# A change to a kernel

A Trainium2 kernel in Tile for eight cores. Each change is traced through the code before it is run; then its result is given, and at the end why.

## The inputs

From the reference program:

~~~python
D_MODEL = 1024
BATCH = 1
SEQ = 4096
DEPTH = 1
CHUNK = 64
N_MIXERS = 2
N_POOL_LAYERS = (DEPTH + N_MIXERS - 1) // N_MIXERS
N_GLA_LAYERS = DEPTH // N_MIXERS
POOL_WIDTH = D_MODEL
POOL_WINDOWS = (2, 4, 8, 16)
POOL_GROUPS = len(POOL_WINDOWS)
POOL_GROUP_DIM = POOL_WIDTH // POOL_GROUPS
GLA_HEADS = 4
GLA_KEY_WIDTH = D_MODEL // 2
GLA_VALUE_WIDTH = D_MODEL
GLA_HEAD_K = GLA_KEY_WIDTH // GLA_HEADS
GLA_HEAD_V = GLA_VALUE_WIDTH // GLA_HEADS
GLA_GATE_RANK = 16
GLA_GATE_NORMALIZER = 16.0
GLA_IN_WIDTH = 2 * GLA_KEY_WIDTH + 2 * GLA_VALUE_WIDTH + GLA_GATE_RANK
RMS_EPS = 1e-6
kernel_name = "hybrid_pool_gla_streaming_trunk"
_drawn_inputs = setup_float32
def setup_float32(seed: int = 0) -> dict:
    key = jax.random.key(0)
    ks = jax.random.split(key, 16)
    nrm = jax.random.normal
    f32 = jnp.float32
    NP, NG = N_POOL_LAYERS, N_GLA_LAYERS
    return {
        "x": nrm(ks[0], (BATCH, SEQ, D_MODEL), f32),
        "norm_w": 1.0 + 0.02 * nrm(ks[1], (DEPTH, D_MODEL), f32),
        "pool_in_w": nrm(ks[2], (NP, D_MODEL, 2 * POOL_WIDTH), f32) * D_MODEL ** -0.5,
        "pool_group_w": nrm(ks[3], (NP, POOL_GROUPS, POOL_GROUP_DIM, POOL_GROUP_DIM), f32) * POOL_GROUP_DIM ** -0.5,
        "pool_group_b": 0.02 * nrm(ks[4], (NP, POOL_GROUPS, POOL_GROUP_DIM), f32),
        "pool_scale": 1.0 + 0.1 * nrm(ks[5], (NP, POOL_WIDTH), f32),
        "pool_out_w": nrm(ks[6], (NP, POOL_WIDTH, D_MODEL), f32) * POOL_WIDTH ** -0.5,
        "gla_in_w": nrm(ks[7], (NG, D_MODEL, GLA_IN_WIDTH), f32) * D_MODEL ** -0.5,
        "gla_gk_w": nrm(ks[8], (NG, GLA_GATE_RANK, GLA_KEY_WIDTH), f32) * GLA_GATE_RANK ** -0.5,
        "gla_gk_b": 0.02 * nrm(ks[9], (NG, GLA_KEY_WIDTH), f32),
        "gla_head_norm_w": 1.0 + 0.02 * nrm(ks[10], (NG, GLA_HEAD_V), f32),
        "gla_out_w": nrm(ks[11], (NG, GLA_VALUE_WIDTH, D_MODEL), f32) * GLA_VALUE_WIDTH ** -0.5,
        "final_norm_w": 1.0 + 0.02 * nrm(ks[12], (D_MODEL,), f32),
    }
def setup_float32(seed=0):
    import zlib
    import numpy as np
    out = dict(_drawn_inputs(seed))
    spreads = {}
    factors = {'norm_w': 3.958, 'pool_group_b': 5.392, 'final_norm_w': 2.888}
    for name, (base, spread) in spreads.items():
        noise = np.random.default_rng([zlib.crc32(name.encode()), seed]).standard_normal(out[name].shape)
        drawn = base * np.exp(spread * noise) if base else spread * noise
        out[name] = __import__('jax').numpy.asarray(drawn.astype(out[name].dtype))
    for name, factor in factors.items():
        out[name] = (out[name] * factor).astype(out[name].dtype)
    return out
def setup_inputs():
    return {k: jnp.asarray(v).astype(jnp.bfloat16) for k, v in setup_float32(0).items()}
~~~

## The kernel

This version passes the check below.

~~~python
import numpy as np
import concourse.bass as bass
from concourse import masks, mybir
from concourse.libnrt import ArmIdentity
from concourse.replica_groups import get_dma_mask_from_physical
F32 = mybir.dt.float32
BF16 = mybir.dt.bfloat16
ACT = mybir.ActivationFunctionType
ALU = mybir.AluOpType
ENG = mybir.EngineType
WINDOWS = (2, 4, 8, 16)
EPS = 1e-6
HALO = 16
ROWS = 512
D = 1024
N_ARM = 128
LINKS = (0, 3, 1, 2)
ORDER = (6, 7, 4, 5, 2, 3, 0, 1)
def input_shard_spec():
    return {"x": (None, ("core_a", "core_b", "hbm"), None)}
def core_table():
    t = np.zeros((8, 130), np.float32)
    for c in range(8):
        t[c, 0] = 0.0 if c == 0 else 1.0
        for g, w in enumerate(WINDOWS):
            for s in range(16):
                t[c, 1 + g * 16 + s] = w / min(s + 1, w) if c == 0 else 1.0
    t[:, 65:129] = 1.0 - t[:, 1:65]
    t[:, 129] = t[:, 1] - 1.0
    return t
def mask_between(src, dst):
    return get_dma_mask_from_physical(src.rid * 8 + src.pnc, dst.rid * 8 + dst.pnc)
def kernel(tc, ins, outs):
    nc = tc.nc
    xr = ins["x"].rearrange("b (t p) d -> (b t) p d", p=128)
    dst = outs[0].rearrange("b (r t p) d -> t p (b r) d", t=4, p=128)
    in_rows = ins["pool_in_w"].rearrange("n d c -> (n d) c")
    in_w = ins["pool_in_w"].rearrange("n (k p) c -> p (n k) c", p=128)
    out_w = ins["pool_out_w"].rearrange("n (k p) c -> p (n k) c", p=128)
    g_w = ins["pool_group_w"].rearrange("n g (k p) c -> p (n g) k c", p=128)
    table = nc.inline_tensor(core_table(), name="core_table")
    where = {a.logical: a.pa for a in (ArmIdentity(k, n=N_ARM) for k in range(N_ARM))}
    with (
        tc.tile_pool(name="const", bufs=1) as cp,
        tc.tile_pool(name="work", bufs=2) as wp,
        tc.tile_pool(name="small", bufs=6) as sp,
        tc.psum_pool(name="pmm", bufs=8) as pmm,
        tc.manual_schedule(engines={ENG.PE, ENG.Activation, ENG.DVE, ENG.Pool, ENG.SP}),
    ):
        recv = cp.tile([128, 4, 7, D], BF16, name="recv")
        wf = cp.tile([128, 8, D], BF16, name="wf")
        xs = [cp.tile([128, D], BF16, name=f"x{t}") for t in range(4)]
        xh = cp.tile([HALO, D], BF16, name="xh")
        idb = cp.tile([128, 128], BF16, name="idb")
        zero = cp.tile([128, 512], BF16, name="zero")
        wg = cp.tile([128, 8, D], BF16, name="wg")
        wo = cp.tile([128, 8, D], BF16, name="wo")
        hal = wo[:HALO]
        ws = cp.tile([128, D], BF16, name="ws")
        mine = cp.tile([128, D], BF16, name="mine")
        gw = cp.tile([128, 4, 2, 256], BF16, name="gw")
        nwr = cp.tile([8, 128], BF16, name="nwr")
        gbr = cp.tile([16, 128], BF16, name="gbr")
        nw = cp.tile([128, 8], F32, name="nw")
        gbc = cp.tile([128, 16], F32, name="gbc")
        gb, sc = gbc[:, 0:8], gbc[:, 8:16]
        tab = cp.tile([128, 130], F32, name="tab")
        btab = cp.tile([128, 6, 16], F32, name="btab")
        srow = cp.tile([1, D], BF16, name="srow")
        gbs = cp.tile([128, 8], F32, name="gbs")
        fw = cp.tile([128, D], BF16, name="fw")
        fws = cp.tile([128, 512], BF16, name="fws")
        x3s = cp.tile([128, 2, 512], BF16, name="x3s")
        both = cp.tile([128, 64], F32, name="both")
        mhalf = cp.tile([128, 1], F32, name="mhalf")
        hT = cp.tile([128, 8, HALO + ROWS], BF16, name="hT")
        sg = cp.tile([128, 8, ROWS], BF16, name="sg")
        v = cp.tile([128, 8, 2 * HALO + ROWS], BF16, name="v")
        os_ = [cp.tile([128, D], BF16, name=f"o{t}") for t in range(4)]
        with tc.collective(
            replica_groups=[list(range(8))], shared_outs=[recv[:], wf[:], hal], sems=22
        ) as cc:
            nc.vector.memset(zero[:], 0.0)
            ones = sp.tile([1, 128], BF16, name="ones")
            warm = sp.tile([128, 1], BF16, name="warm")
            nc.sync.dma_start(out=xs[0][:], in_=xr[0])
            nc.scalar.dma_start(out=srow[:], in_=ins["pool_scale"][:])
            nc.scalar.activation(warm[:], zero[:, 0:1], ACT.Silu)
            nc.sync.dma_start(out=xs[1][:], in_=xr[1])
            nc.scalar.dma_start(out=nwr[:], in_=ins["norm_w"].rearrange("n (k p) -> (n k) p", p=128))
            nc.sync.dma_start(out=wg[:, :, 0:256], in_=in_w[:, :, D : D + 256])
            nc.sync.dma_start(out=xs[2][:], in_=xr[2])
            nc.sync.dma_start(out=xs[3][128 - HALO :, :], in_=xr[3, 128 - HALO :, :])
            pid = nc.sync.partition_id()
            nc.sync.dma_start(out=ws[:], in_=in_rows[bass.ds(pid * 128, 128), 0:D])
            nc.sync.dma_start(out=gw[:], in_=g_w)
            nc.sync.dma_start(out=wg[:, :, 256:512], in_=in_w[:, :, D + 256 : D + 512])
            nc.sync.dma_start(out=xs[3][: 128 - HALO, :], in_=xr[3, : 128 - HALO, :])
            for a in (512, 768):
                nc.sync.dma_start(out=wg[:, :, a : a + 256], in_=in_w[:, :, D + a : D + a + 256])
            nc.sync.dma_start(out=gbr[0:8, :], in_=ins["pool_group_b"].rearrange("n g (k p) -> (n g k) p", p=128))
            nc.sync.dma_start(out=gbr[8:16, :], in_=ins["pool_scale"].rearrange("n (k p) -> (n k) p", p=128))
            nc.sync.dma_start(out=tab[:], in_=table[bass.ds(pid, 1), :].to_broadcast([128, 130]))
            masks.make_identity(nc, idb[:])
            nc.gpsimd.memset(mhalf[:], -0.5)
            nc.gpsimd.tensor_tensor(both[:], idb[:, 0:64], idb[:, 64:128], ALU.add)
            ppid = nc.gpsimd.partition_id()
            nc.vector.memset(ones[:], 1.0)
            nc.vector.memset(v[:, :, 0 : 2 * HALO], 0.0)
            pw = pmm.tile([128, 512], F32, name="pm")
            def spin(n):
                for _ in range(n):
                    nc.tensor.matmul(pw[:], zero[:, 0:128], zero[:], start=True, stop=True)
            spin(8)
            pv = pmm.tile([128, 512], F32, name="pm")[:].bitcast(BF16).rearrange("p (k n) -> p k n", n=128)
            nc.tensor.transpose(pv[:, 0, 0:8], nwr[:], idb[:8, :8])
            spin(2)
            def divide_scale(banks):
                scb = wp.tile([128, D], F32, name="h")
                for g in range(4):
                    src = banks[g // 2][:, g % 2 * 256 : g % 2 * 256 + 256]
                    nc.scalar.activation(scb[:, g * 256 : (g + 1) * 256], src, ACT.Copy, scale=1.0 / WINDOWS[g])
                return scb
            def bias_table():
                pb = narrow()
                nc.tensor.transpose(pb[:, 0, 0:16], gbr[:], idb[:16, :16])
                nc.vector.tensor_copy(gbc[:], pb[:, 0, 0:16])
                nc.vector.tensor_tensor(gbs[:], gb, sc, ALU.mult)
                for m in range(2, 8):
                    nc.vector.tensor_scalar(
                        btab[:, m - 2], tab[:, 65 + m // 2 * 16 : 81 + m // 2 * 16], gbs[:, m : m + 1], None, ALU.mult
                    )
            def stats(src, n, split):
                ss = sp.tile([128, 2], F32, name="ss")
                ms = sp.tile([128, 1], F32, name="ms")
                junk = wp.tile([128, D], BF16, name="junk")
                if split:
                    junk2 = wp.tile([128, 512], BF16, name="junk2")
                    nc.scalar.activation(
                        junk[:n, 0:512], src[:n, 0:512], ACT.Square, scale=1.0 / 32.0, accum_out=ss[:n, 0:1]
                    )
                    nc.vector.scalar_tensor_tensor(
                        junk2[:n],
                        src[:n, 512:],
                        1.0 / 1024.0,
                        src[:n, 512:],
                        ALU.mult,
                        ALU.mult,
                        accum_out=ss[:n, 1:2],
                    )
                    nc.vector.scalar_tensor_tensor(ms[:n], ss[:n, 0:1], EPS, ss[:n, 1:2], ALU.add, ALU.add)
                else:
                    nc.scalar.activation(junk[:n], src[:n], ACT.Square, scale=1.0 / 32.0, accum_out=ss[:n, 0:1])
                    nc.vector.tensor_scalar(ms[:n], ss[:n, 0:1], EPS, None, ALU.add)
                rs = sp.tile([128, 1], F32, name="rs")
                nc.gpsimd.tensor_tensor(rs[:n], ms[:n], mhalf[:n], ALU.pow)
                return rs
            def normalize(src, rs, n, mask):
                xn = wp.tile([128, D], BF16, name="xn")
                if mask is None:
                    nc.vector.tensor_scalar(xn[:n], src[:n], rs[:n], None, ALU.mult)
                else:
                    nc.vector.tensor_scalar(xn[:n], src[:n], rs[:n], mask[:n], ALU.mult, ALU.mult)
                return xn
            def narrow():
                bank = pmm.tile([128, 512], F32, name="pm")
                return bank[:].bitcast(BF16).rearrange("p (k n) -> p k n", n=128)
            def turn(src, n, other=range(5, 8)):
                parts = (narrow(), narrow())
                for k in range(8):
                    nc.tensor.transpose(parts[k in other][:, k, :n], src[:n, k * 128 : (k + 1) * 128], idb[:n, :n])
                return parts
            def evacuate(pt, n, col, scalar=range(5, 8), vector=((0, 5),)):
                for k in scalar:
                    nc.scalar.activation(
                        hT[:, k, col : col + n], pt[k in scalar][:, k, :n], ACT.Copy, scale=nw[:, k : k + 1]
                    )
                for a, b in vector:
                    nc.vector.tensor_tensor(
                        hT[:, a:b, col : col + n],
                        pt[0][:, a:b, :n],
                        nw[:, a:b].unsqueeze(2).to_broadcast([128, b - a, n]),
                        ALU.mult,
                    )
            def gate(m, c0, n):
                pg = pmm.tile([128, 512], F32, name="pm")
                for k in range(8):
                    nc.tensor.matmul(
                        pg[:, :n],
                        wg[:, k, m * 128 : (m + 1) * 128],
                        hT[:, k, HALO + c0 : HALO + c0 + n],
                        start=k == 0,
                        stop=k == 7,
                    )
                nc.scalar.activation(sg[:, m, c0 : c0 + n], pg[:, :n], ACT.Silu)
            def fold_transpose():
                pt = turn(ws, 128, range(4, 8))
                wsT = wp.tile([128, 8, 128], BF16, name="wsT", bufs=1)
                nc.vector.tensor_copy(wsT[:, 0:4], pt[0][:, 0:4])
                nc.scalar.activation(wsT[:, 4:8], pt[1][:, 4:8], ACT.Copy)
                return wsT
            def fold_multiply(wsT, scb):
                for h in range(2):
                    pf = pmm.tile([128, 512], F32, name="pm")
                    for gg in range(2):
                        g = 2 * h + gg
                        for k in range(2):
                            nc.tensor.matmul(
                                pf[:, gg * 256 : (gg + 1) * 256],
                                wsT[:, 2 * g + k, :],
                                gw[:, g, k, :],
                                start=k == 0,
                                stop=k == 1,
                            )
                    cols = slice(h * 512, (h + 1) * 512)
                    nc.vector.tensor_tensor(mine[:, cols], pf[:], scb[:, cols], ALU.mult)
                inc = cc.remote_dma_broadcast_einops(wf[:], mine[:], remote_sem=cc.sems[1], repeat="R p f -> S p R f")
                cc.wait_inc(cc.sems[1], inc, acquire=[wf[:]])
            def give_halo():
                return cc.remote_dma_broadcast_einops(
                    hal, xs[3][128 - HALO :, :], remote_sem=cc.sems[0], repeat="R p f -> S p R f"
                )
            def take_halo():
                cc.wait_inc(cc.sems[0], halo_inc, acquire=[hal])
                nc.gpsimd.tensor_copy(xh[:].unsqueeze(1), hal[:, bass.ds((ppid + 7) % 8, 1), :])
            def load_rest():
                for a in (4, 0):
                    nc.scalar.dma_start(out=wo[:, a : a + 4, :], in_=out_w[:, a : a + 4, :])
                nc.scalar.dma_start(out=fw[:], in_=ins["final_norm_w"][:].unsqueeze(0).to_broadcast([128, D]))
                for i in range(2):
                    ps, cs = slice(64 * i, 64 * i + 64), slice(512 * i, 512 * i + 512)
                    nc.scalar.dma_start(out=x3s[ps], in_=xr[3, :, cs].rearrange("(s p) c -> p s c", s=2))
                    nc.scalar.dma_start(
                        out=fws[ps], in_=ins["final_norm_w"][cs].unsqueeze(0).to_broadcast([64, 512])
                    )
            sums, ys, zs, waiting, late = [], [], [], [], []
            def flush():
                while waiting:
                    waiting.pop(0)()
            def values(t, part, after=None):
                s0, s1 = t * 128, (t + 1) * 128
                b0 = 2 * HALO + s0
                if part == 0:
                    sums.append(wp.tile([128, 8, HALO + 128], F32, name="su"))
                    ys.append(wp.tile([128, 8, 128], BF16, name="y"))
                    zs.append(wp.tile([128, 8, 128], BF16, name="z"))
                su, y, z = sums[t], ys[t], zs[t]
                for p in range(2 * part, 2 * part + 2):
                    pair = ORDER[2 * p : 2 * p + 2]
                    g, w = pair[0] // 2, WINDOWS[pair[0] // 2]
                    ms = slice(pair[0], pair[1] + 1)
                    e0, e1 = (HALO - w if t == 0 else HALO + s0), HALO + s1
                    c0, c1 = HALO + e0, HALO + e1
                    for m in pair:
                        pv = pmm.tile([128, 512], F32, name="pm")
                        for k in range(8):
                            nc.tensor.matmul(
                                pv[:, : e1 - e0],
                                wf[:, k, m * 128 : (m + 1) * 128],
                                hT[:, k, e0:e1],
                                start=k == 0,
                                stop=k == 7,
                            )
                        nc.scalar.activation(v[:, m, c0:c1], pv[:, : e1 - e0], ACT.Copy)
                        if g:
                            nc.vector.tensor_tensor_scan(
                                su[:, m, HALO - (c1 - c0 - 128) :],
                                v[:, m, c0:c1],
                                v[:, m, c0 - w : c1 - w],
                                gbs[:, m : m + 1] if t == 0 else sums[t - 1][:, m, HALO + 127 : HALO + 128],
                                ALU.add,
                                ALU.subtract,
                            )
                        else:
                            nc.vector.scalar_tensor_tensor(
                                z[:, m, :],
                                v[:, m, b0 - 1 : c1 - 1],
                                gbs[:, m : m + 1],
                                v[:, m, b0:c1],
                                ALU.add,
                                ALU.subtract,
                            )
                        if waiting:
                            waiting.pop(0)()
                    def mix(g=g, w=w, ms=ms, c1=c1):
                        if t == 0 and g:
                            first = su[:, ms, HALO : 2 * HALO]
                            fix = tab[:, 1 + g * 16 : 17 + g * 16].unsqueeze(1).to_broadcast([128, 2, 16])
                            nc.vector.tensor_tensor(first, first, fix, ALU.mult)
                            nc.vector.tensor_tensor(first, first, btab[:, ms.start - 2 : ms.stop - 2], ALU.add)
                        elif t == 0:
                            nc.vector.scalar_tensor_tensor(
                                z[:, ms, 0:1], v[:, ms, b0 : b0 + 1], tab[:, 129:130], z[:, ms, 0:1], ALU.mult, ALU.add
                            )
                        if g:
                            nc.vector.scalar_tensor_tensor(
                                z[:, ms, :], v[:, ms, b0:c1], -float(w), su[:, ms, HALO:], ALU.mult, ALU.add
                            )
                    def product(ms=ms):
                        nc.vector.tensor_tensor(y[:, ms, :], z[:, ms, :], sg[:, ms, s0:s1], ALU.mult)
                    waiting.append(mix)
                    (waiting if t < 3 else late).append(product)
                    if after is not None:
                        after[p - 2 * part]()
            state = {}
            def project(t):
                po = [pmm.tile([128, 512], F32, name="pm") for _ in range(2)]
                h = wp.tile([128, D], F32, name="h")
                hf = wp.tile([128, D], BF16, name="xn")
                for part in (range(6), range(6, 8)):
                    for q in range(2):
                        qs = slice(q * 512, (q + 1) * 512)
                        for i in part:
                            k = ORDER[i]
                            nc.tensor.matmul(po[q][:], ys[t][:, k, :], wo[:, k, qs], start=i == 0, stop=i == 7)
                for q in range(2):
                    qs = slice(q * 512, (q + 1) * 512)
                    nc.vector.tensor_tensor(h[:, qs], po[q][:], xs[t][:, qs], ALU.add)
                    nc.gpsimd.tensor_tensor(hf[:, qs], h[:, qs], fw[:, qs], ALU.mult)
                state[t] = h, hf
            def project_last():
                class Part:
                    pass
                def begin(half):
                    a = Part()
                    a.half, a.h, a.hf = half, wp.tile([128, 512], F32, name="h"), wp.tile([128, 512], BF16, name="xn")
                    a.ss = sp.tile([128, 2], F32, name="ss")
                    a.junk = wp.tile([128, 512], BF16, name="junk")
                    return a
                def multiply(a, cs, x_too, meanwhile=None):
                    a.po = pmm.tile([128, 512], F32, name="pm")
                    rows = slice(64 * a.half, 64 * a.half + 64)
                    n = cs.stop - cs.start
                    steps = [(idb[:, rows], xs[3])] * x_too + [(ys[3][:, k, rows], wo[:, k]) for k in ORDER]
                    for i, (lhsT, rhs) in enumerate(steps):
                        for q in range(2):
                            nc.tensor.matmul(
                                a.po[64 * q : 64 * q + 64, :n],
                                lhsT,
                                rhs[:, q * 512 + cs.start : q * 512 + cs.stop],
                                start=i == 0,
                                stop=i == len(steps) - 1,
                            )
                        if i == 3 and meanwhile is not None:
                            meanwhile()
                def absorb(a, cs, i, x_too):
                    src = a.po[:, : cs.stop - cs.start]
                    if not x_too:
                        nc.vector.tensor_tensor(a.h[:, cs], src, x3s[:, a.half, cs], ALU.add)
                        src = a.h[:, cs]
                    nc.scalar.activation(a.junk[:, cs], src, ACT.Square, scale=1.0 / 32.0, accum_out=a.ss[:, i : i + 1])
                    return lambda: nc.vector.tensor_tensor(a.hf[:, cs], src, fws[:, cs], ALU.mult)
                def reduce(a, count, after=None):
                    total = pmm.tile([128, 512], F32, name="pm")
                    for q in range(2):
                        for i in range(count):
                            nc.tensor.matmul(
                                total[64 * q : 64 * q + 64, 0:1],
                                both[:],
                                a.ss[:, i : i + 1],
                                start=i == 0,
                                stop=i == count - 1,
                            )
                    ms = sp.tile([128, 1], F32, name="ms")
                    rs = sp.tile([128, 1], F32, name="rs")
                    nc.vector.tensor_scalar(ms[:], total[:, 0:1], EPS, None, ALU.add)
                    nc.gpsimd.tensor_tensor(rs[:], ms[:], mhalf[:], ALU.pow)
                    if after is not None:
                        after()
                    o = os_[3][:, a.half * 512 : a.half * 512 + 512]
                    nc.scalar.activation(o[:, 0:192], a.hf[:, 0:192], ACT.Copy, scale=rs[:])
                    nc.vector.tensor_scalar(o[:, 192:], a.hf[:, 192:], rs[:], None, ALU.mult)
                    deliver(3 + a.half)
                left, right = slice(0, 256), slice(256, 512)
                a, b = begin(0), begin(1)
                multiply(a, left, False)
                absorb(a, left, 0, False)()
                multiply(a, right, True)
                last = absorb(a, right, 1, True)
                multiply(b, left, False, lambda: reduce(a, 2, last))
                absorb(b, left, 0, False)()
                multiply(b, right, True)
                last = absorb(b, right, 1, True)
                reduce(b, 2, last)
            def rstd(t):
                h, hf = state[t]
                junk = wp.tile([128, D], BF16, name="junk")
                ss = sp.tile([128, 2], F32, name="ss")
                ms = sp.tile([128, 1], F32, name="ms")
                rs = sp.tile([128, 1], F32, name="rs")
                for q in range(2):
                    qs = slice(q * 512, (q + 1) * 512)
                    nc.scalar.activation(
                        junk[:, qs], h[:, qs], ACT.Square, scale=1.0 / 32.0, accum_out=ss[:, q : q + 1]
                    )
                nc.gpsimd.tensor_scalar(ms[:], ss[:, 0:1], ss[:, 1:2], EPS, ALU.add, ALU.add)
                nc.gpsimd.tensor_tensor(rs[:], ms[:], mhalf[:], ALU.pow)
                state[t] = hf, rs
            def finish(t):
                hf, rs = state[t]
                nc.vector.tensor_scalar(os_[t][:], hf[:], rs[:], None, ALU.mult)
                deliver(t)
            def deliver(n):
                t, small = min(n, 3), n >= 3
                part = slice(64 * n - 192, 64 * n - 128) if small else slice(0, 128)
                if small:
                    cols = slice(512 * n - 1536, 512 * n - 1024)
                    parcels = [
                        (os_[3][64 * q : 64 * q + 64, cols], slice(512 * q, 512 * q + 512)) for q in range(2)
                    ]
                else:
                    parcels = [(os_[t][:], slice(0, D))]
                for arm in tc.SwitchCoreId([ENG.Pool, ENG.SP], n=N_ARM):
                    r = arm.logical % 8
                    root = arm.logical - r
                    pa = where[root]
                    spread = {j: mask_between(where[root + j], pa) for j in range(8)}
                    far = {j: LINKS.index((where[root + j].pnc // 2) ^ (pa.pnc // 2)) for j in range(8)}
                    groups = ((0,), (1,), (2,), (3,))
                    pieces = [[j for j in range(1, 8) if far[j] in links] for links in groups]
                    base = 2 + 4 * n
                    if r == 0:
                        if n == 0:
                            cc.wait_entry_barrier(synchronizes=[])
                        for src, cs in parcels:
                            nc.sync.dma_start(out=dst[t, part, 0, cs], in_=src)
                        for i, ranks in enumerate(pieces):
                            total = sum(bin(spread[j]).count("1") for j in ranks) * len(parcels)
                            cc.wait_inc(cc.sems[base + i], total, acquire=[recv[part, t, j - 1] for j in ranks])
                            a, b = ranks[0], ranks[-1] + 1
                            for c, d in [(a, b)] if b - a == len(ranks) else [(j, j + 1) for j in ranks]:
                                nc.sync.dma_start(out=dst[t, part, c:d, :], in_=recv[part, t, c - 1 : d - 1])
                    else:
                        for i, ranks in enumerate(pieces):
                            if r in ranks:
                                for src, cs in parcels:
                                    cc.remote_dma(
                                        recv[part, t, r - 1, cs],
                                        src,
                                        remote_sem=cc.sems[base + i],
                                        pid=pa.pnc,
                                        routing_id=pa.rid,
                                        dma_engine_mask=spread[r],
                                    )
            rs0 = stats(xs[0], 128, True)
            rs1 = stats(xs[1], 128, True)
            xn0 = normalize(xs[0], rs0, 128, None)
            nc.vector.tensor_copy(nw[:], pv[:, 0, 0:8])
            first = range(4)
            pt0 = turn(xn0, 128, first)
            xn1 = normalize(xs[1], rs1, 128, None)
            evacuate(pt0, 128, HALO, first, ((4, 6), (6, 8)))
            banks = [pmm.tile([128, 512], F32, name="pm") for _ in range(2)]
            for q in range(2):
                nc.tensor.matmul(banks[q][:], ones[:], srow[:, q * 512 : (q + 1) * 512], start=True, stop=True)
            halo_inc = give_halo()
            pt1 = turn(xn1, 128)
            evacuate(pt1, 128, HALO + 128)
            rs2 = stats(xs[2], 128, True)
            for m in range(2):
                gate(m, 0, 128)
            wsT = fold_transpose()
            scb = divide_scale(banks)
            for m in range(2):
                gate(m, 128, 128)
            xn2 = normalize(xs[2], rs2, 128, None)
            fold_multiply(wsT, scb)
            pt2 = turn(xn2, 128)
            evacuate(pt2, 128, HALO + 256)
            take_halo()
            for m in (2, 3):
                gate(m, 0, 256)
            rs3 = stats(xs[3], 128, True)
            rsh = stats(xh, HALO, True)
            for m in range(4):
                gate(m, 256, 128)
            load_rest()
            xn3 = normalize(xs[3], rs3, 128, None)
            xnh = normalize(xh, rsh, HALO, tab[:, 0:1])
            pt3 = turn(xn3, 128)
            evacuate(pt3, 128, HALO + 384)
            pth = turn(xnh, HALO)
            evacuate(pth, HALO, 0)
            for m in (4, 5, 6):
                gate(m, 0, 256)
            bias_table()
            gate(7, 0, 256)
            values(0, 0)
            values(0, 1)
            values(1, 0)
            project(0)
            values(1, 1, [lambda: rstd(0), lambda: finish(0)])
            for m in ORDER[0:4]:
                gate(m, 256, 128)
            values(2, 0)
            project(1)
            values(2, 1, [lambda: rstd(1), lambda: finish(1)])
            for m in ORDER[0:2]:
                gate(m, 384, 128)
            flush()
            project(2)
            values(3, 0, [lambda: rstd(2), lambda: finish(2)])
            late[0]()
            values(3, 1)
            flush()
            for p in range(1, 4):
                for m in ORDER[2 * p : 2 * p + 2]:
                    gate(m, 384, 128)
                late[p]()
            project_last()
~~~

## The check

Each version is built for the chip and then run in the instruction-level simulator with its race detector on. The run must end, and the outputs must be finite and agree with the reference within bounds. A version can fail by a data race, a semaphore race, a deadlock, NaN or inf, wrong values, a read of memory that it has not written, or a refusal by the build. The simulator fills memory that was never written with NaN and refuses most reads of bytes that still belong to an earlier tile. Tile gives a tile its slot at its first write; tiles of one tag take their slots in the order in which the code first writes them, while other ready work may be reordered; a deadlock over slots is found when the kernel is built. The race detector takes semaphore waits and drains, with what follows from them, as order. Queue order serves between TensorE's matmuls and transposes, except in the row-tile case below; on another engine it does not order a compute instruction's write after an earlier compute instruction's read, whatever the distance. It also counts as data races, when nothing orders them, two engines on one PSUM bank and 32-partition quadrant, reads included; two matmuls from different row tiles of one tiling mode into one bank and quadrant; and two Pool instructions in which different Q7 cores both read or both write the same 16 partitions, the cores being counted from each operand's start partition. A wait on an engine's compute instruction covers its earlier compute instructions. Most reads of SBUF or PSUM bytes last written under another tensor's name are refused, padding included.

## Change 1, to the kernel above

~~~diff
--- before.py
+++ after.py
@@ -300,9 +300,23 @@
                         nc.vector.tensor_tensor(y[:, ms, :], z[:, ms, :], sg[:, ms, s0:s1], ALU.mult)
                     waiting.append(mix)
                     (waiting if t < 3 else late).append(product)
-                    if after is not None:
-                        after[p - 2 * part]()
+                    if after:
+                        after.pop(0)()
             state = {}
+            def rstd(t):
+                h, hf = state[t]
+                junk = wp.tile([128, D], BF16, name="junk")
+                ss = sp.tile([128, 2], F32, name="ss")
+                ms = sp.tile([128, 1], F32, name="ms")
+                rs = sp.tile([128, 1], F32, name="rs")
+                for q in range(2):
+                    qs = slice(q * 512, (q + 1) * 512)
+                    nc.scalar.activation(
+                        junk[:, qs], h[:, qs], ACT.Square, scale=1.0 / 32.0, accum_out=ss[:, q : q + 1]
+                    )
+                nc.gpsimd.tensor_scalar(ms[:], ss[:, 0:1], ss[:, 1:2], EPS, ALU.add, ALU.add)
+                nc.gpsimd.tensor_tensor(rs[:], ms[:], mhalf[:], ALU.pow)
+                state[t] = hf, rs
             def project(t):
                 po = [pmm.tile([128, 512], F32, name="pm") for _ in range(2)]
                 h = wp.tile([128, D], F32, name="h")
@@ -316,8 +330,9 @@
                 for q in range(2):
                     qs = slice(q * 512, (q + 1) * 512)
                     nc.vector.tensor_tensor(h[:, qs], po[q][:], xs[t][:, qs], ALU.add)
-                    nc.gpsimd.tensor_tensor(hf[:, qs], h[:, qs], fw[:, qs], ALU.mult)
+                    (nc.vector if q else nc.gpsimd).tensor_tensor(hf[:, qs], h[:, qs], fw[:, qs], ALU.mult)
                 state[t] = h, hf
+                rstd(t)
             def project_last():
                 class Part:
                     pass
@@ -350,26 +365,26 @@
                         src = a.h[:, cs]
                     nc.scalar.activation(a.junk[:, cs], src, ACT.Square, scale=1.0 / 32.0, accum_out=a.ss[:, i : i + 1])
                     return lambda: nc.vector.tensor_tensor(a.hf[:, cs], src, fws[:, cs], ALU.mult)
-                def reduce(a, count, after=None):
-                    total = pmm.tile([128, 512], F32, name="pm")
+                def total(a, count, after):
+                    both_sums = pmm.tile([128, 512], F32, name="pm")
                     for q in range(2):
                         for i in range(count):
                             nc.tensor.matmul(
-                                total[64 * q : 64 * q + 64, 0:1],
+                                both_sums[64 * q : 64 * q + 64, 0:1],
                                 both[:],
                                 a.ss[:, i : i + 1],
                                 start=i == 0,
                                 stop=i == count - 1,
                             )
                     ms = sp.tile([128, 1], F32, name="ms")
-                    rs = sp.tile([128, 1], F32, name="rs")
-                    nc.vector.tensor_scalar(ms[:], total[:, 0:1], EPS, None, ALU.add)
-                    nc.gpsimd.tensor_tensor(rs[:], ms[:], mhalf[:], ALU.pow)
-                    if after is not None:
-                        after()
+                    a.rs = sp.tile([128, 1], F32, name="rs")
+                    nc.vector.tensor_scalar(ms[:], both_sums[:, 0:1], EPS, None, ALU.add)
+                    nc.gpsimd.tensor_tensor(a.rs[:], ms[:], mhalf[:], ALU.pow)
+                    after()
+                def scale(a):
                     o = os_[3][:, a.half * 512 : a.half * 512 + 512]
-                    nc.scalar.activation(o[:, 0:192], a.hf[:, 0:192], ACT.Copy, scale=rs[:])
-                    nc.vector.tensor_scalar(o[:, 192:], a.hf[:, 192:], rs[:], None, ALU.mult)
+                    nc.scalar.activation(o[:, 0:192], a.hf[:, 0:192], ACT.Copy, scale=a.rs[:])
+                    nc.vector.tensor_scalar(o[:, 192:], a.hf[:, 192:], a.rs[:], None, ALU.mult)
                     deliver(3 + a.half)
                 left, right = slice(0, 256), slice(256, 512)
                 a, b = begin(0), begin(1)
@@ -377,25 +392,14 @@
                 absorb(a, left, 0, False)()
                 multiply(a, right, True)
                 last = absorb(a, right, 1, True)
-                multiply(b, left, False, lambda: reduce(a, 2, last))
-                absorb(b, left, 0, False)()
+                multiply(b, left, True, lambda: total(a, 2, last))
+                first = absorb(b, left, 0, True)
+                scale(a)
+                first()
                 multiply(b, right, True)
                 last = absorb(b, right, 1, True)
-                reduce(b, 2, last)
-            def rstd(t):
-                h, hf = state[t]
-                junk = wp.tile([128, D], BF16, name="junk")
-                ss = sp.tile([128, 2], F32, name="ss")
-                ms = sp.tile([128, 1], F32, name="ms")
-                rs = sp.tile([128, 1], F32, name="rs")
-                for q in range(2):
-                    qs = slice(q * 512, (q + 1) * 512)
-                    nc.scalar.activation(
-                        junk[:, qs], h[:, qs], ACT.Square, scale=1.0 / 32.0, accum_out=ss[:, q : q + 1]
-                    )
-                nc.gpsimd.tensor_scalar(ms[:], ss[:, 0:1], ss[:, 1:2], EPS, ALU.add, ALU.add)
-                nc.gpsimd.tensor_tensor(rs[:], ms[:], mhalf[:], ALU.pow)
-                state[t] = hf, rs
+                total(b, 2, last)
+                scale(b)
             def finish(t):
                 hf, rs = state[t]
                 nc.vector.tensor_scalar(os_[t][:], hf[:], rs[:], None, ALU.mult)
@@ -422,8 +426,12 @@
                     if r == 0:
                         if n == 0:
                             cc.wait_entry_barrier(synchronizes=[])
-                        for src, cs in parcels:
-                            nc.sync.dma_start(out=dst[t, part, 0, cs], in_=src)
+                        if small:
+                            nc.sync.dma_start(
+                                out=dst[3, part, 0, :].rearrange("p (h c) -> h p c", h=2), in_=os_[3][:, cols]
+                            )
+                        else:
+                            nc.sync.dma_start(out=dst[t, :, 0, :], in_=os_[t][:])
                         for i, ranks in enumerate(pieces):
                             total = sum(bin(spread[j]).count("1") for j in ranks) * len(parcels)
                             cc.wait_inc(cc.sems[base + i], total, acquire=[recv[part, t, j - 1] for j in ranks])
@@ -489,17 +497,18 @@
             values(0, 1)
             values(1, 0)
             project(0)
-            values(1, 1, [lambda: rstd(0), lambda: finish(0)])
+            values(1, 1, [lambda: finish(0)])
             for m in ORDER[0:4]:
                 gate(m, 256, 128)
-            values(2, 0)
+            flush()
             project(1)
-            values(2, 1, [lambda: rstd(1), lambda: finish(1)])
+            values(2, 0, [lambda: finish(1)])
+            values(2, 1)
             for m in ORDER[0:2]:
                 gate(m, 384, 128)
             flush()
             project(2)
-            values(3, 0, [lambda: rstd(2), lambda: finish(2)])
+            values(3, 0, [lambda: finish(2)])
             late[0]()
             values(3, 1)
             flush()
~~~

### Trace

1. The hunks in order.
 - `values`: `after[p - 2 * part]()` becomes `if after: after.pop(0)()`.
 - `rstd` moves above `project` with its text unchanged (tags junk, ss, ms, rs).
 - `project`: the q=1 `hf` product moves from Pool to Vector, and `rstd(t)` is called at its end.
 - `project_last`: `reduce` splits into `total` and `scale`, with `a.rs` carrying the result. Half b's left block now takes `x_too=True`, and its multiply is deferred as `first`, after `scale(a)`.
 - `deliver`: the root's own store of a small part becomes one DMA of os_[3][:, cols] into a rearranged dst.
 - Main sequence: `flush()` and `project(1)` come before `values(2, 0)`, `finish(1)` attaches to it, and the rstd callbacks go.

2. Callbacks. `values(1, 1, [lambda: finish(0)])` runs p=2, where the list has one entry, and pops it. At p=3 the list is empty, hence false. For `after=None` the test is also false. `finish(1)` runs at p=0 of values(2, 0), and `finish(2)` at p=0 of values(3, 0). Each finish runs once, after its project. `finish(t)` unpacks `hf, rs = state[t]`; project writes `h, hf`, then rstd overwrites it with `hf, rs` at once. The tuple shapes agree.

3. Is ys[1] complete when project(1) reads it? Each pair pops at most two entries and appends two, `mix` and `product`. After values(1, 1) the list holds pair 3's mix and product; earlier ones were popped in the two m trips of each following pair. `flush()` issues both. Pair 3 is ORDER[6:8] = (0, 1), so y[:, 0:2] is written before project(1) issues. The sg columns 128:256 it needs come from gate(0/1, 128, 128). For t=0, values(1, 0) p=0 pops the last two before project(0). For t=2, the retained `flush()` precedes project(2). For t=3 only mixes enter `waiting`, and late products are unchanged. No read comes before its write here.

4. Does the new order starve a slot? In wp, with two buffers:
 - su: sums[2] takes sums[0]'s slot, whose last reader is a scan or mix of t=0 or t=1, all issued earlier. The t=2 scan seeds from sums[1], still live.
 - y: ys[2] takes ys[0]'s slot, released by project(0)'s matmuls.
 - h: the order is scb, h0, h1, h2, a.h. scb ends in fold_multiply; h0's last reader is the Square in rstd(0), now earlier than before.
 - xn: hf0 is last read in finish(0), before project(1); hf1 in finish(1), before project(2). a.hf takes hf1's slot and b.hf takes hf2's, with finish(2) long issued.
 - junk: every one is used only inside its own square.
 Small tags have six buffers with short lives. No waiter precedes its releaser in any queue.

5. Vector product in project. `(nc.vector if q else nc.gpsimd)` multiplies h[:, 512:1024] by fw[:, 512:1024] into hf[:, 512:1024]; all are SBUF, start at partition 0 and have 512 columns. h was written by the preceding Vector add. Queue order alone does not make that safe: the Trainium skill's VectorE page says a same-engine read-after-write needs a semaphore. Tile tracks RAW dependencies and emits those. Pool writes only hf[:, 0:512], so the two writers are disjoint, and finish depends on both. fw came from load_rest's DMA, a tracked tile.

6. rstd inside project: Scalar squares h halves into junk, accumulating ss columns 0 and 1; Pool adds and raises. Both columns are written before the read, all SBUF. Pool's ms-to-rs step works on the same partitions as its producer, and is the same pair as before, only earlier. It now stands before the next deliver in Pool's queue, so a root's waits delay it no more than before.

7. Half b's left block. `[(idb[:, rows], xs[3])] * True` gives one step, then eight ys steps: nine in all, with `start` at i=0 and `stop` at i=8. For half 1, rows is 64:128; out partitions 64q:64q+64, 256 columns. idb[:, 64:128] selects rows 64..127 of xs[3], the same rows as ys[3][:, k, rows]. So x is added once, and absorb with x_too=True skips the x3s add. Sums agree with the former path. At i==3 `total(a, 2, last)` issues matmuls into its own bank; the b.po groups are untouched, since first_mm clears bits only in its own bank and quadrants. The two q groups lie in different quadrant pairs, so neither start clears the other.

8. Could ACT and DVE read b.po together? The Square and `first()`'s multiply both read that bank. The Trainium skill's PSUM page counts read against read as a collision. Tile's bank tracker serializes two engines on one bank of a tensor, so the multiply follows the Square by a semaphore. The bank stays held until `first()`; live around it are a's right block, both_sums and b's next block, well within eight. DVE's queue order: ms(a), last(a), scale(a), first(b). scale(a) needs a.rs from Pool, which needs ms(a), earlier. No cycle. The matmuls of multiply(b, right) take another buffer.

9. Are all bytes scaled written? a.hf 0:256 by the immediate call, 256:512 by `last` inside total, before scale(a). b.hf 0:256 by `first()`, 256:512 by total(b, 2, last), before scale(b). a.ss and b.ss columns 0 and 1 come from i=0 and i=1. b.h is now never written nor read, so it takes no slot at a first write. The name `first` is local to project_last, and deliver's integer `total` is local to deliver; neither shadows anything used.

10. Root store. For n=3, part = 0:64 and cols = 0:512; dst[3, part, 0, :] is [64, 1024], rearranged to [2, 64, 512] with h·512 column offset. The source os_[3][:, 0:512] is [128, 512], and row 64q+p holds output row p, columns 512q. Element order h, p, c matches row order: 65,536 elements each side. For n=4, part = 64:128 and cols = 512:1024, likewise. The ranks differ, [2, 64, 512] against [128, 512]; does the builder accept that? The printed lines do not settle it; the SBUF operand's partitions stay in dim 0 with unit row step, and counts and order agree. The non-small store dst[t, :, 0, :] equals the old 0:128 and 0:D slices.

11. Semaphores. `len(parcels)` remains 2 for small and 1 otherwise, and senders still loop over parcels, so waits of `total` match increments. base = 2 + 4n reaches 18..21 for n=4, below 22. Delivers still run in order 0 to 4. Non-root cores wait on nothing from root's delivery, so the later deliver(3) creates no cross-core cycle. os_[3]'s half-b columns are disjoint from those in flight.

12. Weighing. No ordering, value or slot fault follows from the steps. The riskiest new access is the root's single store with unlike ranks, closed as far as printed by the equal 65,536-element count and matching order; its acceptance by the builder is the residual risk. The deferred PSUM read by `first()` is closed by Tile's bank serialization. The forecast is a pass.

Verdict before the run: it passes the check (chance of passing: 77 in 100).

### Result

The version passed the check.

## Why change 1 passed

A near version read memory that it had not written, or went out of bounds:

~~~text
concourse.bass_interp.WorkerFailure: Worker process crashed during simulation: 1 (exit code 1), 2 (exit code 1), 3 (exit code 1), 4 (exit code 1), 5 (exit code 1), 6 (exit code 1), 7 (exit code 1), 8 (exit code 1)
Worker 1 raised RuntimeError: Attempt to read data for sbuf tensor y_618 (id: 78) accessed memory that's uninitialized
(The other workers' errors are in this exception's `raised`, and on stderr.)
~~~

From that version to this one:

~~~diff
--- before.py
+++ after.py
@@ -501,4 +501,5 @@
             for m in ORDER[0:4]:
                 gate(m, 256, 128)
+            flush()
             project(1)
             values(2, 0, [lambda: finish(1)])
~~~

The easiest place to break is the new position of `project(1)`. For t below 3, `values` queues a pair's `mix` and `product` in `waiting`, and a later m trip pops them. After `values(1, 1)`, two entries remain: the mix and product of pair (0, 1), the last of `ORDER`. That product is the only writer of `y[:, 0:2]` in `ys[1]`. The kernel before the change issued `values(2, 0)` ahead of `project(1)`; its first two m trips popped both entries. The change moves `project(1)` ahead of `values(2, 0)`, and the four `gate` calls between pop nothing. The added `flush()` now calls the two entries: for this pair at t = 1 the mix issues nothing, and the product writes `y[:, 0:2]`.

The near version differs only by lacking that line. Its `project(1)` multiplies `ys[t][:, k, :]` for every k in `ORDER`, so k = 0 and 1 are read before any instruction has written them. The run stops with `y_618` "uninitialized". The message does not give the columns; 0:2 is likely, from the code.

The rule comes from code and message: dependencies follow the order in which the code issues instructions, and a product still in a Python list is no instruction. The same pattern holds elsewhere: `values(1, 0)` drains before `project(0)`, and the retained `flush()` before `project(2)`.

On a chip. No chip run of this version is shown, and a pass in the simulator leaves that open.

The trace in hindsight. The forecast was right. Step 3 decided it: it counted the two entries left after `values(1, 1)`, matched them to ORDER[6:8] = (0, 1), and closed the read of `y[:, 0:2]` with `flush()`, the very line that the near version lacks. Recounted: nine matmul steps in half b's left block, 65,536 elements on each side of the root store (2·64·512 and 128·512), and bases up to 18 with slots to 21 under `sems=22`. The pass settles step 10's open doubt for the builder and simulator: the store of [128, 512] into [2, 64, 512] is accepted. Step 8 rested on Tile's bank tracking, and the run raised no PSUM conflict.

To carry over. When a change moves a consumer ahead of a call that drained a list of deferred writers, count the entries still queued at the new place and find the line that issues them before the read.
